# Tuning pass over the stick-breaking score matmuls, the opening activation-table load and the tensor engine's warm-up

A Trainium2 kernel in raw Bass, reviewed for correctness before it was run.

## The reference

~~~python
import math
import jax, jax.numpy as jnp
from jax import lax
import numpy as np
D_MODEL = 1024
BATCH = 1
SEQ = 512
DEPTH = 1
CHUNK = 64
D_MIX = D_MODEL
D_SSM = D_MIX // 2
D_ATT = D_MIX - D_SSM
SSM_GROUP = 16
N_SSM_GROUPS = D_SSM // SSM_GROUP
SSM_STATE = 64
HEAD_DIM = 64
N_HEADS = D_ATT // HEAD_DIM
LEFT_CHUNKS = 8
BAND = (LEFT_CHUNKS + 1) * CHUNK
MAX_REL = 128
D_FF = -(-8 * D_MODEL // (3 * 256)) * 256
D_IN = D_SSM + 3 * D_ATT
EPS = 1e-6
DT_MIN = 1e-3
DT_MAX = 1e-1
def rmsnorm(x, g):
    xf = x.astype(jnp.float32)
    y = xf * lax.rsqrt(jnp.mean(xf * xf, axis=-1, keepdims=True) + EPS)
    return (y * g.astype(jnp.float32)).astype(x.dtype)
def s5_mixer(u, lam_re, lam_im, log_dt, b_re, b_im, c_re, c_im, d_skip, w_glu, b_glu):
    bsz, seq, _ = u.shape
    f32 = jnp.float32
    uf = u.astype(f32).reshape(bsz, seq, N_SSM_GROUPS, SSM_GROUP)
    lam = lax.complex(lam_re.astype(f32), lam_im.astype(f32))
    dt = jnp.exp(log_dt.astype(f32))[:, None]
    lam_bar = jnp.exp(lam * dt)
    b_mat = lax.complex(b_re.astype(f32), b_im.astype(f32))
    b_bar = ((lam_bar - 1.0) / lam)[..., None] * b_mat
    bu = jnp.einsum('bsgh,gph->bsgp', uf.astype(jnp.complex64), b_bar)
    a = jnp.broadcast_to(lam_bar, bu.shape)
    def combine(left, right):
        a_l, b_l = left
        a_r, b_r = right
        return a_r * a_l, a_r * b_l + b_r
    _, states = lax.associative_scan(combine, (a, bu), axis=1)
    c_mat = lax.complex(c_re.astype(f32), c_im.astype(f32))
    y = jnp.einsum('bsgp,ghp->bsgh', states, c_mat).real + d_skip.astype(f32) * uf
    y = jax.nn.gelu(y.reshape(bsz, seq, D_SSM))
    y = y * jax.nn.sigmoid(y @ w_glu.astype(f32) + b_glu.astype(f32))
    return y.astype(u.dtype)
def chunked_attention(q, k, v, rel_bias):
    bsz, seq, _ = q.shape
    n_chunks = seq // CHUNK
    shp = (bsz, n_chunks, CHUNK, N_HEADS, HEAD_DIM)
    qc, kc, vc = q.reshape(shp), k.reshape(shp), v.reshape(shp)
    pad = ((0, 0), (LEFT_CHUNKS, 0), (0, 0), (0, 0), (0, 0))
    kp, vp = jnp.pad(kc, pad), jnp.pad(vc, pad)
    kb = jnp.concatenate([kp[:, j:j + n_chunks] for j in range(LEFT_CHUNKS + 1)], axis=2)
    vb = jnp.concatenate([vp[:, j:j + n_chunks] for j in range(LEFT_CHUNKS + 1)], axis=2)
    key_chunk = jnp.arange(n_chunks)[:, None] - LEFT_CHUNKS + (jnp.arange(BAND) // CHUNK)[None, :]
    valid = key_chunk >= 0
    rel = jnp.arange(BAND)[None, :] - LEFT_CHUNKS * CHUNK - jnp.arange(CHUNK)[:, None]
    idx = jnp.clip(rel, -MAX_REL, MAX_REL) + MAX_REL
    bias = rel_bias.astype(jnp.float32)[:, idx]
    scores = jnp.einsum('bnqhd,bnkhd->bhnqk', qc, kb).astype(jnp.float32) / math.sqrt(HEAD_DIM)
    scores = scores + bias[None, :, None, :, :]
    scores = jnp.where(valid[None, None, :, None, :], scores, -1e30)
    probs = jax.nn.softmax(scores, axis=-1)
    out = jnp.einsum('bhnqk,bnkhd->bnqhd', probs.astype(v.dtype), vb)
    return out.reshape(bsz, seq, D_ATT)
def first_inputs(seed: int = 0) -> dict:
    key = jax.random.key(seed)
    ks = jax.random.split(key, 24)
    f32 = jnp.float32
    L, G, P, H = DEPTH, N_SSM_GROUPS, SSM_STATE, SSM_GROUP
    def nrm(k, shape, scale):
        return jax.random.normal(k, shape, f32) * scale
    def gain(k, n):
        return 1.0 + 0.05 * jax.random.normal(k, (L, n), f32)
    lam_re = -0.5 + 0.01 * jax.random.normal(ks[3], (L, G, P), f32)
    lam_im = math.pi * jnp.arange(P, dtype=f32)[None, None, :] + 0.01 * jax.random.normal(ks[4], (L, G, P), f32)
    log_dt = jax.random.uniform(ks[5], (L, G), f32, math.log(DT_MIN), math.log(DT_MAX))
    return {
        "x": jax.random.normal(ks[0], (BATCH, SEQ, D_MODEL), f32),
        "norm_mix_g": gain(ks[1], D_MODEL),
        "w_in": nrm(ks[2], (L, D_MODEL, D_IN), D_MODEL ** -0.5),
        "ssm_lam_re": lam_re,
        "ssm_lam_im": lam_im,
        "ssm_log_dt": log_dt,
        "ssm_b_re": nrm(ks[6], (L, G, P, H), (2.0 * H) ** -0.5),
        "ssm_b_im": nrm(ks[7], (L, G, P, H), (2.0 * H) ** -0.5),
        "ssm_c_re": nrm(ks[8], (L, G, H, P), (2.0 * P) ** -0.5),
        "ssm_c_im": nrm(ks[9], (L, G, H, P), (2.0 * P) ** -0.5),
        "ssm_d": nrm(ks[10], (L, G, H), 1.0),
        "ssm_w_glu": nrm(ks[11], (L, D_SSM, D_SSM), D_SSM ** -0.5),
        "ssm_b_glu": nrm(ks[12], (L, D_SSM), 0.02),
        "attn_rel_bias": nrm(ks[13], (L, N_HEADS, 2 * MAX_REL + 1), 0.5),
        "norm_ssm_out_g": gain(ks[14], D_SSM),
        "norm_att_out_g": gain(ks[15], D_ATT),
        "w_out": nrm(ks[16], (L, D_MIX, D_MODEL), D_MIX ** -0.5),
        "norm_ffn_g": gain(ks[17], D_MODEL),
        "w_gate": nrm(ks[18], (L, D_MODEL, D_FF), D_MODEL ** -0.5),
        "w_up": nrm(ks[19], (L, D_MODEL, D_FF), D_MODEL ** -0.5),
        "w_down": nrm(ks[20], (L, D_FF, D_MODEL), D_FF ** -0.5),
        "norm_final_g": 1.0 + 0.05 * jax.random.normal(ks[21], (D_MODEL,), f32),
    }
def first_block(x, norm_mix_g, w_in, ssm_lam_re, ssm_lam_im, ssm_log_dt, ssm_b_re, ssm_b_im,
              ssm_c_re, ssm_c_im, ssm_d, ssm_w_glu, ssm_b_glu, attn_rel_bias,
              norm_ssm_out_g, norm_att_out_g, w_out, norm_ffn_g, w_gate, w_up, w_down,
              norm_final_g):
    for l in range(DEPTH):
        h = rmsnorm(x, norm_mix_g[l])
        proj = h @ w_in[l]
        u_ssm = proj[..., :D_SSM]
        q = proj[..., D_SSM:D_SSM + D_ATT]
        k = proj[..., D_SSM + D_ATT:D_SSM + 2 * D_ATT]
        v = proj[..., D_SSM + 2 * D_ATT:]
        y_ssm = s5_mixer(u_ssm, ssm_lam_re[l], ssm_lam_im[l], ssm_log_dt[l], ssm_b_re[l], ssm_b_im[l],
                         ssm_c_re[l], ssm_c_im[l], ssm_d[l], ssm_w_glu[l], ssm_b_glu[l])
        y_att = chunked_attention(q, k, v, attn_rel_bias[l])
        mixed = jnp.concatenate([rmsnorm(y_ssm, norm_ssm_out_g[l]),
                                 rmsnorm(y_att, norm_att_out_g[l])], axis=-1)
        x = x + mixed @ w_out[l]
        h2 = rmsnorm(x, norm_ffn_g[l])
        x = x + (jax.nn.silu(h2 @ w_gate[l]) * (h2 @ w_up[l])) @ w_down[l]
    return rmsnorm(x, norm_final_g)
DEPTH_2 = 4
N_MIXERS = 3
SB_HEAD_DIM = 128
SB_HEADS = D_MODEL // SB_HEAD_DIM
DIFF_HALF_DIM = 128
DIFF_HEADS = D_MODEL // (2 * DIFF_HALF_DIM)
MEM_HEAD_DIM = 64
MEM_HEADS = 4
MEM_LEN = 256
MEM_WIDTH = MEM_HEADS * MEM_HEAD_DIM
MIX_WIDTH = D_MODEL
IN_WIDTH = 3 * MIX_WIDTH + MEM_WIDTH
OUT_IN_WIDTH = MIX_WIDTH + MEM_WIDTH
CONV_WIDTH = 3
D_FF_2 = -(-8 * D_MODEL // (3 * 256)) * 256
BLOCK_Q = 128
N_DIFF = (DEPTH_2 + 1) // 3
N_CONV = DEPTH_2 // 3
NORM_EPS = 1e-6
HEAD_NORM_EPS = 1e-5
LAMBDA_STD = 0.1
def _rmsnorm(x, g, eps=NORM_EPS):
    xf = x.astype(jnp.float32)
    y = xf * lax.rsqrt(jnp.mean(xf * xf, axis=-1, keepdims=True) + eps)
    return (y * g.astype(jnp.float32)).astype(x.dtype)
def _heads(t, n_heads, d):
    b, s, _ = t.shape
    return t.reshape(b, s, n_heads, d).transpose(0, 2, 1, 3)
def _rev_cumsum(u):
    shp = u.shape
    nc = shp[-1] // BLOCK_Q
    uc = u.reshape(shp[:-1] + (nc, BLOCK_Q))
    r = jnp.arange(BLOCK_Q)
    tri = (r[:, None] >= r[None, :]).astype(u.dtype)
    within = jnp.einsum('...cj,js->...cs', uc, tri, precision=lax.Precision.HIGHEST)
    c = jnp.arange(nc)
    later = (c[:, None] > c[None, :]).astype(u.dtype)
    suffix = jnp.einsum('...k,kc->...c', within[..., 0], later,
                        precision=lax.Precision.HIGHEST)
    return (within + suffix[..., None]).reshape(shp)
def _stick_breaking(cols):
    b, seq, _ = cols.shape
    q = _heads(cols[..., :MIX_WIDTH], SB_HEADS, SB_HEAD_DIM) * (SB_HEAD_DIM ** -0.5)
    k = _heads(cols[..., MIX_WIDTH:2 * MIX_WIDTH], SB_HEADS, SB_HEAD_DIM)
    v = _heads(cols[..., 2 * MIX_WIDTH:], SB_HEADS, SB_HEAD_DIM)
    outs = []
    for i in range(seq // BLOCK_Q):
        end = (i + 1) * BLOCK_Q
        qb = q[:, :, i * BLOCK_Q:end]
        z = jnp.einsum('bhqd,bhkd->bhqk', qb, k[:, :, :end]).astype(jnp.float32)
        qpos = i * BLOCK_Q + jnp.arange(BLOCK_Q)
        mask = jnp.arange(end)[None, :] < qpos[:, None]
        u = jnp.where(mask, jax.nn.softplus(z), 0.0)
        a = jnp.where(mask, jnp.exp(z - _rev_cumsum(u)), 0.0)
        outs.append(jnp.einsum('bhqk,bhkd->bhqd', a.astype(v.dtype), v[:, :, :end]))
    o = jnp.concatenate(outs, axis=2)
    return o.transpose(0, 2, 1, 3).reshape(b, seq, MIX_WIDTH)
def _diff_attention(cols, lam_q1, lam_k1, lam_q2, lam_k2, g_head, layer_idx):
    b, seq, _ = cols.shape
    scale = DIFF_HALF_DIM ** -0.5
    qh = cols[..., :MIX_WIDTH].reshape(b, seq, DIFF_HEADS, 2, DIFF_HALF_DIM) * scale
    kh = cols[..., MIX_WIDTH:2 * MIX_WIDTH].reshape(b, seq, DIFF_HEADS, 2, DIFF_HALF_DIM)
    q1 = qh[..., 0, :].transpose(0, 2, 1, 3)
    q2 = qh[..., 1, :].transpose(0, 2, 1, 3)
    k1 = kh[..., 0, :].transpose(0, 2, 1, 3)
    k2 = kh[..., 1, :].transpose(0, 2, 1, 3)
    v = _heads(cols[..., 2 * MIX_WIDTH:], DIFF_HEADS, 2 * DIFF_HALF_DIM)
    lambda_init = 0.8 - 0.6 * math.exp(-0.3 * layer_idx)
    f32 = jnp.float32
    lam = (jnp.exp(jnp.sum(lam_q1.astype(f32) * lam_k1.astype(f32)))
           - jnp.exp(jnp.sum(lam_q2.astype(f32) * lam_k2.astype(f32))) + lambda_init)
    slopes = 2.0 ** (-8.0 * jnp.arange(1, DIFF_HEADS + 1, dtype=f32) / DIFF_HEADS)
    outs = []
    for i in range(seq // BLOCK_Q):
        end = (i + 1) * BLOCK_Q
        qpos = i * BLOCK_Q + jnp.arange(BLOCK_Q)
        dist = (qpos[:, None] - jnp.arange(end)[None, :]).astype(f32)
        mask = dist >= 0.0
        bias = -slopes[:, None, None] * dist
        def probs(qq, kk):
            s = jnp.einsum('bhqd,bhkd->bhqk', qq[:, :, i * BLOCK_Q:end],
                           kk[:, :, :end]).astype(f32) + bias
            return jax.nn.softmax(jnp.where(mask, s, -jnp.inf), axis=-1)
        a = probs(q1, k1) - lam * probs(q2, k2)
        outs.append(jnp.einsum('bhqk,bhkd->bhqd', a.astype(v.dtype), v[:, :, :end]))
    o = jnp.concatenate(outs, axis=2).transpose(0, 2, 1, 3)
    o = _rmsnorm(o, g_head, HEAD_NORM_EPS) * (1.0 - lambda_init)
    return o.reshape(b, seq, MIX_WIDTH)
def _short_conv(cols, conv_w):
    gate_b = cols[..., :MIX_WIDTH]
    gate_c = cols[..., MIX_WIDTH:2 * MIX_WIDTH]
    h = cols[..., 2 * MIX_WIDTH:]
    u = gate_c * h
    y = lax.conv_general_dilated(
        u, conv_w[:, None, :].astype(u.dtype),
        window_strides=(1,), padding=[(CONV_WIDTH - 1, 0)],
        dimension_numbers=('NWC', 'WIO', 'NWC'),
        feature_group_count=MIX_WIDTH)
    return gate_b * y
def _memory_attention(mq, mem_n, w_kv):
    b, seq, _ = mq.shape
    kv = mem_n @ w_kv
    km = kv[..., :MEM_WIDTH].reshape(b, MEM_LEN, MEM_HEADS, MEM_HEAD_DIM)
    vm = kv[..., MEM_WIDTH:].reshape(b, MEM_LEN, MEM_HEADS, MEM_HEAD_DIM)
    q = mq.reshape(b, seq, MEM_HEADS, MEM_HEAD_DIM)
    s = jnp.einsum('bshd,bmhd->bhsm', q, km).astype(jnp.float32) * MEM_HEAD_DIM ** -0.5
    p = jax.nn.softmax(s, axis=-1)
    o = jnp.einsum('bhsm,bmhd->bshd', p.astype(vm.dtype), vm)
    return o.reshape(b, seq, MEM_WIDTH)
def _swiglu(x, w_in, w_out):
    gu = x @ w_in
    return (jax.nn.silu(gu[..., :D_FF_2]) * gu[..., D_FF_2:]) @ w_out
def second_inputs(seed: int = 0) -> dict:
    key = jax.random.key(seed)
    ks = jax.random.split(key, 17)
    f32 = jnp.float32
    n = lambda k, shape, s: jax.random.normal(k, shape, f32) * s
    return {
        "x": n(ks[0], (BATCH, SEQ, D_MODEL), 1.0),
        "mem": n(ks[1], (BATCH, MEM_LEN, D_MODEL), 1.0),
        "g_mix": 1.0 + n(ks[2], (DEPTH_2, D_MODEL), 0.02),
        "w_in": n(ks[3], (DEPTH_2, D_MODEL, IN_WIDTH), D_MODEL ** -0.5),
        "w_mem_kv": n(ks[4], (DEPTH_2, D_MODEL, 2 * MEM_WIDTH), D_MODEL ** -0.5),
        "w_o": n(ks[5], (DEPTH_2, OUT_IN_WIDTH, D_MODEL), OUT_IN_WIDTH ** -0.5),
        "g_ffn": 1.0 + n(ks[6], (DEPTH_2, D_MODEL), 0.02),
        "w_ffn_in": n(ks[7], (DEPTH_2, D_MODEL, 2 * D_FF_2), D_MODEL ** -0.5),
        "w_ffn_out": n(ks[8], (DEPTH_2, D_FF_2, D_MODEL), D_FF_2 ** -0.5),
        "lam_q1": n(ks[9], (N_DIFF, DIFF_HALF_DIM), LAMBDA_STD),
        "lam_k1": n(ks[10], (N_DIFF, DIFF_HALF_DIM), LAMBDA_STD),
        "lam_q2": n(ks[11], (N_DIFF, DIFF_HALF_DIM), LAMBDA_STD),
        "lam_k2": n(ks[12], (N_DIFF, DIFF_HALF_DIM), LAMBDA_STD),
        "g_diff_head": 1.0 + n(ks[13], (N_DIFF, 2 * DIFF_HALF_DIM), 0.02),
        "conv_w": n(ks[14], (N_CONV, CONV_WIDTH, D_MODEL), CONV_WIDTH ** -0.5),
        "g_mem": 1.0 + n(ks[15], (D_MODEL,), 0.02),
        "g_final": 1.0 + n(ks[16], (D_MODEL,), 0.02),
    }
def second_block(x, mem, g_mix, w_in, w_mem_kv, w_o, g_ffn, w_ffn_in, w_ffn_out,
              lam_q1, lam_k1, lam_q2, lam_k2, g_diff_head, conv_w, g_mem, g_final):
    mem_n = _rmsnorm(mem, g_mem)
    for i in range(DEPTH_2):
        kind = i % N_MIXERS
        j = i // N_MIXERS
        hn = _rmsnorm(x, g_mix[i])
        proj = hn @ w_in[i]
        cols, mq = proj[..., :3 * MIX_WIDTH], proj[..., 3 * MIX_WIDTH:]
        if kind == 0:
            mix = _stick_breaking(cols)
        elif kind == 1:
            mix = _diff_attention(cols, lam_q1[j], lam_k1[j], lam_q2[j], lam_k2[j],
                                  g_diff_head[j], i)
        else:
            mix = _short_conv(cols, conv_w[j])
        mo = _memory_attention(mq, mem_n, w_mem_kv[i])
        x = x + jnp.concatenate([mix, mo], axis=-1) @ w_o[i]
        x = x + _swiglu(_rmsnorm(x, g_ffn[i]), w_ffn_in[i], w_ffn_out[i])
    return _rmsnorm(x, g_final)
def setup_inputs(seed=0):
    out = dict(first_inputs(seed))
    for name, value in second_inputs(seed + 1).items():
        if name != "x":
            out[name + "_2"] = value
    return out
def reference(
    x, norm_mix_g, w_in, ssm_lam_re, ssm_lam_im, ssm_log_dt, ssm_b_re, ssm_b_im, ssm_c_re,
    ssm_c_im, ssm_d, ssm_w_glu, ssm_b_glu, attn_rel_bias, norm_ssm_out_g, norm_att_out_g, w_out,
    norm_ffn_g, w_gate, w_up, w_down, norm_final_g, mem_2, g_mix_2, w_in_2, w_mem_kv_2, w_o_2,
    g_ffn_2, w_ffn_in_2, w_ffn_out_2, lam_q1_2, lam_k1_2, lam_q2_2, lam_k2_2, g_diff_head_2,
    conv_w_2, g_mem_2, g_final_2,
):
    x = first_block(
        x, norm_mix_g, w_in, ssm_lam_re, ssm_lam_im, ssm_log_dt, ssm_b_re, ssm_b_im, ssm_c_re,
        ssm_c_im, ssm_d, ssm_w_glu, ssm_b_glu, attn_rel_bias, norm_ssm_out_g, norm_att_out_g,
        w_out, norm_ffn_g, w_gate, w_up, w_down, norm_final_g,
    )
    return second_block(
        x, mem_2, g_mix_2, w_in_2, w_mem_kv_2, w_o_2, g_ffn_2, w_ffn_in_2, w_ffn_out_2,
        lam_q1_2, lam_k1_2, lam_q2_2, lam_k2_2, g_diff_head_2, conv_w_2, g_mem_2, g_final_2,
    )
_drawn_inputs = setup_inputs
def setup_inputs(seed=0):
    import zlib
    import numpy as np
    out = dict(_drawn_inputs(seed))
    spreads = {}
    factors = {'ssm_lam_re': 8.0,
     'ssm_b_glu': 6.737,
     'lam_k1_2': 8.0,
     'g_diff_head_2': 4.678,
     'g_mem_2': 8.0,
     'g_final_2': 2.741}
    for name, (base, spread) in spreads.items():
        noise = np.random.default_rng([zlib.crc32(name.encode()), seed]).standard_normal(out[name].shape)
        drawn = base * np.exp(spread * noise) if base else spread * noise
        out[name] = __import__('jax').numpy.asarray(drawn.astype(out[name].dtype))
    for name, factor in factors.items():
        out[name] = (out[name] * factor).astype(out[name].dtype)
    return out
~~~

## The kernel before

This version passed the check below.

Parts that the change does not touch are left out, as marked.

~~~python
import math
from contextlib import ExitStack
import concourse.bass as bass
from concourse import mybir
F32 = mybir.dt.float32
F32R = mybir.dt.float32r
ALU = mybir.AluOpType
ACT = mybir.ActivationFunctionType
AX = mybir.AxisListType
P = 128
T = 512
TT = T // P
D = 1024
KD = D // P
FF = 2816
KF = FF // P
DS = 512
GRP, HG, NS = 32, 16, 64
ST = GRP * NS // P
NH1, DH1 = 8, 64
MAXREL = 128
NL = 4
NH2, DH2 = 8, 128
MEM, MH, MD = 256, 4, 64
WIN2 = 3 * D + MH * MD
KO = (D + MH * MD) // P
BANK = 512
UNIT = 2048
NEG, BIG = -1e30, 3e38
EPS, HEPS = 1e-6, 1e-5
# ... lines 31 to 33 left out
U_KV = U_DN1 + 12
U_L0 = U_KV + 2 * NL
L_V, L_O, L_GU, L_DN = 9, 13, 21, 43
PER_LAYER = 55
UNITS = U_L0 + NL * PER_LAYER
ZK = {0: 0, 1: 512, 3: 896, 2: 1024}
ZQ = {0: 0, 2: 128, 3: 512, 1: 1024}
ZW = 1280
# ... lines 42 to 46 left out
C_SSM, C_ATT, C_BGLU, C_D, C_DIFF, C_LAM, C_END = 104, 108, 112, 116, 120, 122, 126
C_CONV = 126
# ... lines 49 to 59 left out
MZ, MTR, MPV = ([f + 2 * h for h in range(4)] for f in (8, 11, 12))
KZ = [20, 24, 28, 32, 36, 40, 47, 52]
KTURN = [23, 27, 31, 35, 39, 43, 51, 55]
KQK = [18, 22, 26, 30, 34, 38, 46, 50]
KPV = [25, 29, 33, 37, 41, 45, 53, 56]
DZ = [20, 28, 36, 48]
# ... lines 66 to 85 left out
def build(nc, A, out, ext_dram):
    with ExitStack() as ctx:
        sems = {}
        def S(name):
            if name not in sems:
                sems[name] = ctx.enter_context(nc.semaphore(name))
# ... lines 92 to 150 left out
        skew = nc.dram_tensor("bias_skew", (NH1, P, 640), F32, kind="Internal").ap()
        assert top[0] <= 229344, top[0]
        NC = T // 4
# ... lines 154 to 206 left out
        ps = ctx.enter_context(nc.psum_tensor("ps", [P, 8 * BANK], F32))
# ... lines 208 to 211 left out
        HALF = T // 2
        banks_of = ps[:, :].rearrange("p (b n) -> p b n", b=8)
        ABANK, BBANK, DBANK = (2, 5), (4, 7), (3, 6)
        FORM = {"A11": 0, "S1": 1, "A12": 2, "S2": 3, "S4": 4, "S3": 5, "A22": 6}
        STREAMED = 10
# ... lines 217 to 310 left out
        TMP = QKV2 + 24576
        rest = at("rest", TMP, [P, ZW + 8])
        stick = at("stick", TMP + 5152, [P, ZW])
        WIDE = ZK[3]
# ... lines 315 to 338 left out
        LAMBDA_INIT = 0.8 - 0.6 * math.exp(-0.3)
# ... lines 340 to 468 left out
        def _(pool):
# ... lines 470 to 497 left out
            RND = 1.5 * 2.0 ** 23
# ... lines 499 to 596 left out
        def _(act):
# ... lines 598 to 688 left out
                    sum_high("S1", p, form_hi)
                if j == 0 and not first:
                    act.wait_ge(acc_free, at_turn(i, 2, gc + 1))
                    a.activation(gs[:, :, :], gs[:, :, :], ACT.Silu).then_inc(silu_done, 1)
                if not first:
                    early()
                done(4)
                if not last:
                    act.wait_ge(unit_used, at_turn(i, 2, u0 + 2 + j))
                    odd_high(p, 1 - slot, 1 - j)
                    done(5)
                    summed(6)
                    sums_high(p)
            def swiglu(s, u0, gc, r, between=None):
                p = u0 % 2
                act.wait_ge(unit_used, u0)
                for t in range(KD):
                    a.activation(hg[:, t, :], x[:, t, :], ACT.Identity, scale=col(gain_col(r) + t)).then_inc(ffn_hi, 1)
                for k, t in enumerate((0, 2, 1, 3)):
                    if k == 2:
                        norm(r, 0)
                    act.wait_ge(sum_made, 64 * s + k + 1)
                    a.activation(th[t][:, :, :], traw[:, t, :, :], ACT.Copy).then_inc(ffn_hi, 1)
                act.wait_ge(unit_used, u0 + 1)
                raw_here(u0, 0, 2)
                corner_high("A11", p, p, form_hi)
                corner_high("A12", p, p, ffn_hi)
                act.wait_ge(sum_made, 64 * s + 5)
                sum_high("S1", p, form_hi)
                act.wait_ge(S("rstd_row"), r + 1)
                a.activation(rstd, bank(0), ACT.Copy, scale=-1.0).then_inc(rstd_ready, 1)
                a.activation(rs2[:, 1, :], bank(0), ACT.Copy).then_inc(S("rs2_ready"), 1)
                act.wait_ge(acc_free, gc + 1)
                a.activation(gs[:, :, :], gs[:, :, :], ACT.Silu).then_inc(silu_done, 1)
                act.wait_ge(sum_made, 64 * s + 6)
                sum_high("S2", p, ffn_hi)
                act.wait_ge(unit_used, u0 + 2)
                act.wait_ge(sum_made, 64 * s + 7)
                sum_high("S4", p, form_hi)
                corner_high("A22", p, p, form_hi)
                def turn(i):
                    for j in range(2):
                        seven(s, u0, gc, i, j)
                turn(0)
                act.wait_ge(acc_free, gc + 2)
                a.activation(a0h[:, :], actr[:, 0, :], ACT.Copy).then_inc(ffn_hi, 1)
                with act.Fori(1, STREAMED - 1) as i:
                    turn(i)
                turn(STREAMED - 1)
                act.wait_ge(product_done, 120 * s + 6 * 19 + 4)
                high_half(u0 + 22, 0, ffn_hi)
                act.wait_ge(form_lo, 80 * (s + 1))
                a.activation(ringh[0][:, 1, :], actr[:, 1, :], ACT.Copy).then_inc(ffn_hi, 1)
                high_half(u0 + 22, 1, hi_made)
                act.wait_ge(act_scaled, 6 * s + 1)
                a.activation(ringh[0][:, 2:4, :], actr[:, 2:4, :], ACT.Copy).then_inc(ffn_hi, 1)
                ahead(u0, 10, 2, 1)
                act_high(s, u0, 1)
                act.wait_ge(acc_free, gc + 21)
                a.activation(gs[:, :, :], gs[:, :, :], ACT.Silu).then_inc(silu_done, 1)
                for i in range(2):
                    for j in range(6):
                        d = 6 * i + j
                        if d == 11 and s:
                            residual(r + 1, range(4, 7))
                        if d == 4:
                            second_pass_high(s, u0)
                        else:
                            ahead(u0 + 22, i, 6, j)
                            if d + 2 < 12:
                                act_high(s, u0, d + 2)
                        if d == 11 and not s:
                            residual(r + 1, range(4, 7))
                        if between and i and j in (2, 4):
                            memory_high(range(4) if j == 2 else range(4, KD))
                        if s == NL and d == 9:
                            first_columns()
                    if i == 0:
                        if between:
                            between()
                        residual(r + 1, range(4))
                residual(r + 1, range(7, 8))
            act.wait_ge(S("gain_ready"), 1)
            def first_high(f):
                act.wait_ge(S("x_tr"), f + 1)
                a.activation(hh[:, f, :], bank((4, 5, 6, 7, 2, 3, 4, 5)[f]), ACT.Identity, scale=col(C_MIX1 + f)).then_inc(h_hi, 1)
            for f in range(2):
                first_high(f)
            act.wait_ge(S("half_loaded"), 16)
            a.activation(whi[:, 0, 0:UNIT // 2], raw[:, 0, 0:UNIT // 2], ACT.Copy).then_inc(S("half_hi"), 1)
            for f in range(2, 4):
                first_high(f)
            act.wait_ge(loaded[0], 16)
            a.activation(whi[:, 0, UNIT // 2:UNIT], raw[:, 0, UNIT // 2:UNIT], ACT.Copy).then_inc(hi_made, 1)
            act.wait_ge(S("ssp_ready"), 1)
            a.activation(ssp[:, 2, :], ssp[:, 2, :], ACT.Exp).then_inc(S("exp_ready"), 1)
            for f in range(4, 6):
                first_high(f)
            act.wait_ge(S("a_ready"), 1)
            a.activation(rmod[:, :], prep[:, 0, :], ACT.Exp).then_inc(S("exp_ready"), 1)
            for f in range(6, KD):
                first_high(f)
            high(1, 16, None)
            for part in range(3):
                act.wait_ge(S(f"x_part{part}"), 16 if part else 32)
            for t in range(TT):
                a.activation(xsq[:, :], xtok[:, t, :], ACT.Square, accum_out=sums[:, 0, t:t + 1]).then_inc(S("token_sq"), 1)
                act.wait_ge(S("token_sq"), t + 1)
            a.activation(sd[:, :], sums[:, 0, :], ACT.Sqrt, bias=epsc[:, :], scale=1.0 / D).then_inc(sd_ready, 1)
            def v_rows(u, ts):
                for t in ts:
                    src = bank(2 * (u % 2) + t // 2, 256, 256 * (t % 2))
                    e = a.activation(v1[:, t, 256 * (u % 2):256 * (u % 2) + 256], src, ACT.Copy, scale=rstdc[:, t:t + 1])
                e.then_inc(S("in_taken"), 1)
            def small_vectors():
                act.wait_ge(S("rows_tr"), 2)
                a.activation(cols[:, 8:C_END], bank(4, C_END - 8, 8), ACT.Copy).then_inc(S("cols_ready"), 1)
                a.activation(cols[:, C_CONV:C_CONV + 24], bank(4, 24, P), ACT.Copy).then_inc(S("cols_ready"), 1)
                a.activation(dcol[:, :], bank(4, ST, P + 32), ACT.Copy).then_inc(S("cols_ready"), 1)
                a.activation(gdiff[:, :], bank(4, 2, C_DIFF), ACT.Copy, scale=1.0 - LAMBDA_INIT).then_inc(S("cols_ready"), 1)
                for r in range(2):
                    src = bank(5 + r).rearrange("p (i g h) -> p i g h", i=ST, g=2)
                    for gi in range(2):
                        rows = slice(NS * gi, NS * gi + NS)
                        a.activation(cc[rows, r, :, :], src[rows, :, gi, :], ACT.Copy).then_inc(S("cols_ready"), 1)
            for u in range(7):
                if u < 5:
                    ahead(u)
                if u == 2:
                    small_vectors()
                if u == 6:
                    act.wait_ge(unit_used, 7)
                    v_rows(6, range(TT))
                if u == 3:
                    act.wait_ge(S("rows_tr"), 3)
                    for c in range(4):
                        src = bank(4 + c).rearrange("p (s i r) -> p i s r", s=4, i=4)
                        a.activation(utok[:, 4 * c:4 * c + 4, :, :], src, ACT.Copy).then_inc(S("utok_ready"), 1)
                if u == 4:
                    act.wait_ge(S("rows_tr"), 4)
                    a.activation(ut[:, :, :].rearrange("p i c -> p (i c)"), bank(4, 4 * BANK), ACT.Copy).then_inc(S("ut_ready"), 1)
                    for half in range(2):
                        if half:
                            ahead(5)
                        act.wait_ge(S("bl_tr"), half + 1)
                        act.wait_ge(S("ext_stored"), 16)
                        a.activation(bl[:, 8 * half:8 * half + 8, :, :].rearrange("p i r n -> p (i r n)"), bank(4, 4 * BANK),
                                     ACT.Copy).then_inc(S("bl_ready"), 1)
            def half_square(n, c):
                m = 4 * n + c
                if m >= 2:
                    act.wait_ge(S("hn_sum"), m - 1)
                a.activation(sqb[:, m % 2, :], (ya, yg)[n][:, c, :], ACT.Square).then_inc(S("hn_sq"), 1)
            def half_root(n):
                act.wait_ge(S("hn_ssum"), n + 1)
                a.activation(hrst[:, :], bank(4 * n), ACT.Sqrt, bias=epsc[:, :], scale=1.0 / DS).then_inc(S("hn_sd"), 1)
            def gelu(c):
                act.wait_ge(S("yg_ready"), c + 1)
                a.activation(yg[:, c, :], yg[:, c, :], ACT.Gelu_apprx_tanh).then_inc(S("gelu"), 1)
                act.wait_ge(S("gelu"), c + 1)
                act.wait_ge(S("ssm_y"), 4)
                a.activation(gh[:, c, :], yg[:, c, :], ACT.Copy).then_inc(S("gelu_hi"), 1)
            def tap_rows(half):
                act.wait_ge(S("k_added"), half + 1)
                taps = bank(4, 2 * BANK).rearrange("p (i n) -> p i n", i=8)
# ... lines 854 to 879 left out
            def exponentials(t):
                for i in range(4):
                    act.wait_ge(S("a1_s"), 4 * t + i + 1)
                    z = pbuf[t % 2][:, ZQ[i]:ZQ[i] + wq(i)]
                    a.activation(z, z, ACT.Exp, bias=mx[:, t % 2, i:i + 1], scale=-1.0,
                                 accum_out=sums[:, t % 2, i:i + 1]).then_inc(S("a1_exp"), 1)
            def scaled(t):
# ... lines 887 to 973 left out
            def memory_exp(l, h, src):
# ... lines 975 to 978 left out
                for i in range(4):
                    a.activation(mp[h % 2][:, i, :], src[:, MEM * i:MEM * (i + 1)], ACT.Exp, bias=ngm[:, h % 2, i:i + 1],
                                 scale=MD ** -0.5, accum_out=sums[:, h % 2, i:i + 1]).then_inc(S("m_exp"), 1)
            def memory_turned(l, h, b):
# ... lines 983 to 1035 left out
            def differential_slot(s):
                if s == DZ[0]:
                    act.wait_ge(S("d_lamsum"), 1)
                    a.activation(lam[:, 2:4], bank(3, 2), ACT.Exp).then_inc(S("d_lamexp"), 1)
                for c in range(2):
                    for hd in at_slot(DZ, s, 1 + c):
                        act.wait_ge(S("d_ngm"), 2 * hd + c + 1)
                        for i in range(4):
                            z = dp[c][:, ZQ[i]:ZQ[i] + wq(i)]
                            a.activation(z, z, ACT.Exp, bias=ngm[:, c, i:i + 1],
                                         accum_out=sums[:, c, i:i + 1]).then_inc(S("d_exp"), 1)
                for hd in at_slot(DZ, s, 5):
# ... lines 1048 to 1932 left out
        def _(pe):
# ... lines 1934 to 1961 left out
            XH, XL = (lambda k: hh[:, k, :]), (lambda k: hl[:, k, :])
            AH, AL = (lambda k: act2[:, k, 0, :]), (lambda k: act2[:, k, 1, :])
# ... lines 1964 to 1976 left out
            def first_turn(r, u0, b, nb):
# ... lines 1978 to 1983 left out
                for ks in (range(4), range(4, KD)):
                    e = feature_tiles((u0 + 1) % 2, lambda c: bank(b + 2 + c), XH, XL, ks=ks)[1]
                    if ks[0] == 0:
                        norm_row(r, nb)
                e.then_inc(unit_used, 1)
            def warm(n):
                for _ in range(n):
                    tr(bank(0, P), ident[:, :], ident[:, :])
            pe.wait_ge(const_ready, 1)
            warm(12)
            pe.wait_ge(S("x_part0"), 32)
            tr(bank(2, 8), rows_a[C_MIX1:C_MIX1 + 8, :], ident[0:8, 0:8]).then_inc(S("rows_tr"), 1)
            def x_tile(f):
                for t in range(TT):
                    e = tr(bank((4, 5, 6, 7, 2, 3, 4, 5)[f], P, P * t), xtok[:, t, P * f:P * f + P], ident[:, :])
                e.then_inc(S("x_tr"), 1)
            def inputs_to_states(n):
                for r in range(2):
                    for j in range(4):
                        i = 4 * n + j
                        e = mm(bank((6 if n else 4) + r, NC, NC * j), bl[:, i, r, :], ut[:, i, :], start=True, stop=True,
                               skip_group_check=True)
                e.then_inc(S("ssm_b"), 1)
            def turn_matrix(half):
                for j in range(16):
                    i, r = 8 * half + j // 2, j % 2
                    e = tr(bank(4 + j // 4, P, P * (j % 4)), bl_nat[:, i, r, :, :, :].rearrange("p s g h -> p (s g h)"), ident[:, :])
                e.then_inc(S("bl_tr"), 1)
            def tap_matrix(half):
                for j in range(8):
                    i = 8 * half + j
                    for r in range(2):
                        e = mm(bank(4 + j // 4, P, P * (j % 4)), bl_nat[:, i, r, :, :, :].rearrange("p s g h -> p (s g h)"),
                               cl[:, i, r, 0:4, :, :].rearrange("p s g h -> p (s g h)"), start=r == 0, stop=r == 1, skip_group_check=True)
                e.then_inc(S("k_mm"), 1)
            def between(u, c):
                if (u, c) == (1, 0):
                    pe.wait_ge(x_new, 5)
                    norm_row(0)
                if (u, c) == (2, 1):
                    pe.wait_ge(S("rows_ready"), 1)
                    pe.wait_ge(rstd_ready, 3)
                    pe.wait_ge(x_new, KD)
                    tr(bank(4, C_END), rows_a[0:C_END, :], ident[0:C_END, 0:C_END])
                    tr(bank(4, 24, P), rows_b[0:24, :], ident[0:24, 0:24])
                    tr(bank(4, ST, P + 32), rows_d[0:ST, :], ident[0:ST, 0:ST])
                    for r in range(2):
                        for g in range(4):
                            e = tr(bank(5 + r, P, P * g), craw[:, r, g, :, :].rearrange("p d s -> p (d s)"), ident[:, :])
                    e.then_inc(S("rows_tr"), 1)
                if (u, c) == (3, 1):
                    pe.wait_ge(acc_free, 2)
                    pe.wait_ge(S("cols_ready"), 8)
                    for g in range(4):
                        for s in range(4):
                            e = tr(bank(4 + g, P, P * (3 - s)), uf[:, g, NC * s:NC * s + NC], ident[:, :])
                    e.then_inc(S("rows_tr"), 1)
                if (u, c) == (4, 0):
                    pe.wait_ge(S("utok_ready"), 4)
                    for i in range(ST):
                        e = tr(bank(4 + i // 4, NC, NC * (i % 4)), utok[:, i, :, :].rearrange("p s r -> p (s r)"), ident[:, :])
                    e.then_inc(S("rows_tr"), 1)
                if (u, c) == (5, 0):
                    pe.wait_ge(S("ut_ready"), 1)
                    pe.wait_ge(S("bl_made"), 4)
                    turn_matrix(0)
                if (u, c) == (5, 1):
                    pe.wait_ge(S("bl_ready"), 1)
                    turn_matrix(1)
                if (u, c) == (6, 0):
                    pe.wait_ge(S("bl_ready"), 2)
                    inputs_to_states(0)
                    inputs_to_states(1)
                if (u, c) == (7, 0):
                    pe.wait_ge(S("first_spread"), 1)
                    pe.wait_ge(S("cl_ready"), 8)
                    pe.wait_ge(S("ssm_t"), 4)
                    tap_matrix(0)
            for f in range(4):
                if f == 2:
                    pe.wait_ge(S("x_part1"), 16)
                x_tile(f)
            warm(22)
            pe.wait_ge(S("half_lo"), 1)
            for k in range(KD):
                if k == 2:
                    pe.wait_ge(S("rows_s_ready"), 1)
                    for r in range(3):
                        e = tr(bank(3, ST, ST * r), rows_s[0:ST, r, :], ident[0:ST, 0:ST])
                    e.then_inc(S("ssp_tr"), 1)
                    pe.wait_ge(S("x_part2"), 16)
                    x_tile(4)
                    pe.wait_ge(S("ssp_ready"), 1)
                    x_tile(5)
                if k == 4:
                    unit_ready(0)
                    for f in (6, 7):
                        pe.wait_ge(x_new, f - 5)
                        x_tile(f)
                pe.wait_ge(h_ready, k + 1)
                for c in range(2):
                    w = slice(256 * k + P * c, 256 * k + P * c + P)
                    e = three(bank(c), whi[:, 0, w], wlo[:, 0, w], hh[:, k, :], hl[:, k, :], k == 0, k == KD - 1)
            e.then_inc(unit_used, 1)
            for u in range(1, 8):
                unit_ready(u)
                if u == 1:
                    pe.wait_ge(x_new, 4)
                else:
                    pe.wait_ge(acc_free, u - 1)
                for c in range(2):
                    if u < 6:
                        for k in range(KD):
                            w = slice(256 * k + P * c, 256 * k + P * c + P)
                            e = three(bank(2 * (u % 2) + c), whi[:, u % 2, w], wlo[:, u % 2, w], hh[:, k, :], hl[:, k, :], k == 0, k == KD - 1)
                    else:
                        for t in (2 * c, 2 * c + 1):
                            dst = ps[:, 2 * BANK * (u % 2) + 256 * t:2 * BANK * (u % 2) + 256 * t + 256]
                            for k in range(KD):
                                hs, ls = hh[:, k, P * t:P * t + P], hl[:, k, P * t:P * t + P]
                                w = slice(256 * k, 256 * k + 256)
                                mm(dst, hs, whi[:, u % 2, w], start=k == 0, stop=False, skip_group_check=True)
                                mm(dst, ls, whi[:, u % 2, w], start=False, stop=False, skip_group_check=True)
                                e = mm(dst, hs, wlo[:, u % 2, w], start=False, stop=k == KD - 1, skip_group_check=True)
                    if c:
                        e.then_inc(unit_used, 1)
                    elif u == 7:
                        e.then_inc(S("v_first"), 1)
                    between(u, c)
            pe.wait_ge(S("in_taken"), 2)
            def outputs(n):
                pe.wait_ge(S("ssm_t"), (14 * 2 + 4, 14 * 3 + 4, 14 * 3, 14 * 4)[n])
                pe.wait_ge(S("t_rows"), 4 if n < 2 else 8)
                if n >= 2:
                    pe.wait_ge(S("yg_ready"), n)
                pe.wait_ge(S("pool_set"), 29)
                for j in range(4):
                    i, dst = 4 * n + j, bank(6, P, P * j)
                    mm(dst, ut[:, i, :], tm[:, i, :], start=True, stop=False, skip_group_check=True)
                    for r in range(2):
                        e = mm(dst, st[r][:, n % 2, j, :], cl[:, i, r, 1:5, :, :].rearrange("p s g h -> p (s g h)"), start=False, stop=r == 1,
                               skip_group_check=True)
                e.then_inc(S("ssm_y"), 1)
            def outputs_turned(n):
                pe.wait_ge(S("ytok_ready"), n + 1)
                if n == 0:
                    pe.wait_ge(S("ssm_t"), 14 * 3 + 4)
                for t in range(4):
                    e = tr(bank(6 if n else 7, NC, NC * t), ytok[:, t, :], ident[:, :])
                e.then_inc(S("ssm_ytr"), 1)
            def values(f):
                pe.wait_ge(S("a1_pt"), 2 * f + 2)
                if f:
                    pe.wait_ge(S("ya_ready"), f)
                else:
                    pe.wait_ge(S("yg_ready"), 1)
                for j in range(4):
                    for r in range(2):
                        h = 2 * f + r
                        e = mm(ps[64 * r:64 * r + 64, 7 * BANK + P * j:8 * BANK], v1[:, j, DH1 * h:DH1 * h + DH1],
                               ptb[r][:, ZK[j]:ZK[j] + wk(j)], start=j == 0, stop=j == 3, skip_group_check=True)
                e.then_inc(S("a1_pv"), 1)
            def turned(h):
                if h:
                    pe.wait_ge(S("a1_pt"), h)
# ... lines 2149 to 2198 left out
            pe.wait_ge(S("a1_s"), 4 * NH1)
            warm(14)
            turned(7)
            warm(10)
            values(3)
            def half_ssum(n):
# ... lines 2205 to 2371 left out
            pe.wait_ge(S("kv_taken"), 2 * NL - 1)
            def memory_scores(l, m, b):
                f, a = divmod(m, 2)
                for i in range(2):
                    for r in range(2):
                        rows, t = slice(64 * r, 64 * r + 64), P * (2 * a + i)
                        e = mm(bank(b + r, MEM, MEM * i), mq[rows, f, t:t + P], km[rows, l, f, :], start=i == 0,
                               stop=True, skip_group_check=True)
                e.then_inc(S("m_z"), 1)
            def memory_turn(l, h, b):
                pe.wait_ge(S("m_p"), MH * l + h + 1)
                for j in range(2):
                    for i in range(4):
                        e = tr(bank(b + j, P, P * i), mp[h % 2][:, i, P * j:P * j + P], ident[:, :])
                e.then_inc(S("m_tr"), 1)
            def memory_values(l, m):
                f, a = divmod(m, 2)
                o = memory_bank(l, f) * BANK + 256 * a
                pe.wait_ge(S("m_pt"), MH * l + m + 1)
                for j in range(2):
                    for r in range(2):
                        h = 2 * f + r
                        e = mm(ps[64 * r:64 * r + 64, o:o + 256], vm[:, l, j, MD * h:MD * h + MD],
                               mt[:, j, 256 * r:256 * r + 256], start=j == 0, stop=j == 1, skip_group_check=True)
                e.then_inc(S("m_pv"), 1)
            def memory_step(n):
                if n % 2 == 0 and 4 <= n <= 10:
                    memory_values(2, (n - 4) // 2)
                if n % 2 == 0 and 2 <= n <= 8:
                    memory_scores(2, (n - 2) // 2, 4)
                if n % 2 and 3 <= n <= 9:
                    memory_turn(2, (n - 3) // 2, 4)
            def memory_slot(l, s):
                for h in at_slot(MPV, s):
                    if h == 0:
                        pe.wait_ge(acc_free, g_in(l) + 2)
                    memory_values(l, h)
                for h in at_slot(MZ, s):
                    if h:
                        pe.wait_ge(S("m_exp"), 4 * (MH * l + h))
                    else:
                        pe.wait_ge(acc_free, g_in(l) + 1)
                    memory_scores(l, h, 6)
                for h in at_slot(MTR, s):
                    if h:
                        pe.wait_ge(S("m_pt"), MH * l + h)
                    memory_turn(l, h, 0)
            def stick_slot(l, s):
                base, m0 = NH2 * (l // 3), 8 + 10 * l
                for h in at_slot(KPV, s):
                    pe.wait_ge(S("k_at"), 2 * (base + h + 1))
                    pe.wait_ge(S("k_al"), base + h + 1)
                    pe.wait_ge(S("v_lo"), (base + h) // 2 + 1)
                    if h:
                        pe.wait_ge(mix_ready, m0 + 2 + h)
                    pe.wait_ge(acc_free, g_in(l) + evicted(3 + 3 * (h // 2), 1))
                    for j in range(4):
                        dst, keys, c = bank(3, T - P * j, P * j), slice(ZK[j], ZK[j] + wk(j)), slice(P * (h % 2), P * (h % 2) + P)
                        if j < 2:
                            three(dst, v_hi[:, j, c], v_lo[:, j, c], sticks_hi[:, keys], sticks_lo[:, keys], j == 0, False)
                            continue
                        e = mm(dst, vp[h // 2 % 2][:, j, c], sticks_t[:, ZK[j] - WIDE:ZK[j] - WIDE + wk(j)],
                               start=False, stop=j == 3, skip_group_check=True)
                    e.then_inc(S("k_o"), 1)
                for h in at_slot(KTURN, s):
                    pe.wait_ge(S("k_step"), 9 * (base + h + 1))
                    for j in (0, 1, 3, 2):
                        for i in range(j, 4):
                            o = ZK[j] + P * (i - j)
                            e = tr(ps[:, o:o + P], stick[:, ZQ[i] + P * j:ZQ[i] + P * j + P], ident[:, :])
                    e.then_inc(S("k_tr"), 1)
                for h in at_slot(KZ, s):
                    if h:
                        pe.wait_ge(S("k_at"), 2 * (base + h))
                        pe.wait_ge(S("k_al"), base + h)
                    else:
                        pe.wait_ge(mix_ready, m0 + 2)
                    pe.wait_ge(acc_free, g_in(l) + evicted(2 + 3 * (h // 2), h % 2))
                    q, k = qp[h // 2 % 2], kp[h // 2 % 2]
                    pe.wait_ge(S("qk_lo"), 2 * (base + h + 1))
                    for i in (0, 2, 3, 1):
                        dst, rows = ps[:, ZQ[i]:ZQ[i] + wq(i)], slice(P * i, P * i + P)
                        if i > 1:
                            three(dst, qk_hi[:, 0, rows], qk_lo[:, 0, rows], qk_hi[:, 1, 0:wq(i)], qk_lo[:, 1, 0:wq(i)], i != 2, True)
                            continue
                        e = mm(dst, q[:, h % 2, rows], k[:, h % 2, 0:wq(i)], start=True, stop=True, skip_group_check=True)
                    e.then_inc(S("k_z"), 1)
            def differential_slot(m0, s):
                g0 = g_in(1)
                if s == DZ[0] - 1:
                    pe.wait_ge(S("d_lam"), 2)
                    pe.wait_ge(mix_ready, m0 + 1)
                    mm(bank(3, 2), ones[:, :], lam[:, 0:2], start=True, stop=True).then_inc(S("d_lamsum"), 1)
                for hd in at_slot(DZ, s, 7):
                    pe.wait_ge(S("d_sq"), 3 * (hd + 1))
                    if hd:
                        pe.wait_ge(S("d_sd"), hd)
                    else:
                        pe.wait_ge(S("d_lamexp"), 1)
                    mm(bank(3), ones[:, :], osq[0][:, :], start=True, stop=True).then_inc(S("d_ssum"), 1)
                for hd in at_slot(DZ, s, 6):
                    pe.wait_ge(S("d_pt"), hd + 1)
                    if hd:
                        pe.wait_ge(S("d_on"), 2 * hd)
                    pe.wait_ge(acc_free, g0 + evicted(3 + 3 * hd, 1))
                    for d in range(2):
                        for j in range(4):
                            e = mm(bank(6 + d, T - P * j, P * j), vp[hd % 2][:, j, P * d:P * d + P],
                                   dpt[:, ZK[j]:ZK[j] + wk(j)], start=j == 0, stop=j == 3, skip_group_check=True)
                    e.then_inc(S("d_pv"), 1)
                for hd in at_slot(DZ, s, 5):
                    pe.wait_ge(S("d_p"), 8 * (hd + 1))
                    for j in (0, 1, 3, 2):
                        for i in range(j, 4):
                            o = ZK[j] + P * (i - j)
                            e = tr(ps[:, o:o + P], dp[0][:, ZQ[i] + P * j:ZQ[i] + P * j + P], ident[:, :])
                    e.then_inc(S("d_tr"), 1)
                for c in range(2):
                    for hd in at_slot(DZ, s, c):
                        m = 2 * hd + c
                        if c:
                            pe.wait_ge(S("d_s"), 4 * m)
                        elif hd:
                            pe.wait_ge(S("d_pt"), hd)
                        else:
                            pe.wait_ge(mix_ready, m0 + 2)
                        pe.wait_ge(acc_free, g0 + evicted(2 + 3 * hd, c))
                        for i in (0, 2, 3, 1):
                            e = mm(ps[:, ZQ[i]:ZQ[i] + wq(i)], qp[hd % 2][:, c, P * i:P * i + P], kp[hd % 2][:, c, 0:wq(i)],
                                   start=i != 2, stop=True, skip_group_check=True)
                        e.then_inc(S("d_z"), 1)
            def slot_step(l, s):
                memory_slot(l, s)
                if l == 1:
                    differential_slot(8 + 10 * l, s)
                else:
                    stick_slot(l, s)
            def quarter(slot, stream, q):
                half = q // 2
                if stream == 2:
                    dst = bank(4 + half, 256, 256 * (q % 2))
                    for k in range(KD):
                        hs, ls = hh[:, k, P * q:P * q + P], hl[:, k, P * q:P * q + P]
                        w = slice(256 * k, 256 * k + 256)
                        mm(dst, hs, whi[:, slot, w], start=k == 0, stop=False, skip_group_check=True)
                        mm(dst, ls, whi[:, slot, w], start=False, stop=False, skip_group_check=True)
                        e = mm(dst, hs, wlo[:, slot, w], start=False, stop=k == KD - 1, skip_group_check=True)
                    return e
                for k in range(4 * (q % 2), 4 * (q % 2) + 4):
                    w = slice(256 * k + P * half, 256 * k + P * half + P)
                    e = three(bank(4 + half), whi[:, slot, w], wlo[:, slot, w], hh[:, k, :], hl[:, k, :], k == 0, k == KD - 1)
                return e
            for l in range(NL):
                u0, g0, m0, r = u_layer(l), g_in(l), 8 + 10 * l, 3 + 2 * l
                first_turn(r, u0, 0, 6)
                if l == 0:
                    pe.wait_ge(S("kv_taken"), 2 * NL)
                for n in range(2, L_O):
                    unit_ready(u0 + n)
                    if l == 2:
                        pe.wait_ge(acc_free, g0 + n - 1)
                        feature_tiles((u0 + n) % 2, lambda c: bank(2 * (n % 2) + c), XH, XL)[1].then_inc(unit_used, 1)
                        memory_step(n)
                        continue
                    for q in range(4):
# ... lines 2537 to 2598 left out
_INS = [
# ... lines 2600 to 2605 left out
def kernel(**inputs):
# ... lines 2607 to 2612 left out
    for name in _INS:
        a = _np.ascontiguousarray(inputs[name])
        arrays[f"in_{name}"] = a
        aps[name] = nc.dram_tensor(f"in_{name}", a.shape, _mybir.dt.from_np(a.dtype), kind="ExternalInput").ap()
    out = nc.dram_tensor("out_dram", (T, D), _mybir.dt.float32, kind="ExternalOutput").ap()
    ext_dram = nc.dram_tensor("bias_rows", (NH1, 640), _mybir.dt.float32, kind="Internal").ap()
# ... lines 2619 to 2622 left out
~~~

## The change

The change trims time in three places. It loads the exponential's activation table at the head of the scalar engine's stream, so that the load overlaps the first transfers. It also cuts the second run of warm-up transposes from 22 to 12. In the stick-breaking layers it moves the score tile of query rows 128 to 255 from a plain fp32 matmul to the three-product high/low form already used for rows 256 to 511, leaving only the first 128-row tile in plain fp32.

~~~diff
--- before.py
+++ after.py
@@ -767,8 +767,9 @@
                         if between:
                             between()
                         residual(r + 1, range(4))
                 residual(r + 1, range(7, 8))
+            a.preload_act_table(ACT.Exp)
             act.wait_ge(S("gain_ready"), 1)
             def first_high(f):
                 act.wait_ge(S("x_tr"), f + 1)
                 a.activation(hh[:, f, :], bank((4, 5, 6, 7, 2, 3, 4, 5)[f]), ACT.Identity, scale=col(C_MIX1 + f)).then_inc(h_hi, 1)
@@ -2062,9 +2063,9 @@
             for f in range(4):
                 if f == 2:
                     pe.wait_ge(S("x_part1"), 16)
                 x_tile(f)
-            warm(22)
+            warm(12)
             pe.wait_ge(S("half_lo"), 1)
             for k in range(KD):
                 if k == 2:
                     pe.wait_ge(S("rows_s_ready"), 1)
@@ -2450,9 +2451,9 @@
                     q, k = qp[h // 2 % 2], kp[h // 2 % 2]
                     pe.wait_ge(S("qk_lo"), 2 * (base + h + 1))
                     for i in (0, 2, 3, 1):
                         dst, rows = ps[:, ZQ[i]:ZQ[i] + wq(i)], slice(P * i, P * i + P)
-                        if i > 1:
+                        if i > 0:
                             three(dst, qk_hi[:, 0, rows], qk_lo[:, 0, rows], qk_hi[:, 1, 0:wq(i)], qk_lo[:, 1, 0:wq(i)], i != 2, True)
                             continue
                         e = mm(dst, q[:, h % 2, rows], k[:, h % 2, 0:wq(i)], start=True, stop=True, skip_group_check=True)
                     e.then_inc(S("k_z"), 1)
~~~

## The check

The check is the build for the chip, then a run in the instruction-level simulator with its race detector on. The run must end, and the outputs must be finite and agree with the reference within bounds. The ways it can end:

A. it passes
B. a data race: two accesses to the same memory (SBUF, PSUM or DRAM) that nothing orders, a PSUM bank conflict among them
C. a semaphore race: a wait that different increments can meet, or an increment or clear that is not ordered with a wait and can change what the wait sees
D. deadlock or hang: instructions wait on each other for ever, whether the build finds the cycle, the simulator stops, or the run times out
E. NaN or inf turns up in an output or on the way
F. wrong values: finite, but they differ from the reference by more than the check allows
G. a read of memory that was never written or still holds another tile's data, or an access out of bounds
H. the build refuses the kernel: no space, an operand or instruction that the hardware rules do not allow, or a check of the builder such as low-precision accumulation
I. the chip stops the program with an error

## The review, before the run

**Score matmuls in `stick_slot`, the least trusted place.** The loop is `for i in (0, 2, 3, 1)`, and after it comes `e.then_inc(S("k_z"), 1)`. Only the plain branch, `e = mm(...)`, binds `e`. The split branch calls `three(...)` without keeping its result and then runs `continue`.

Before the change, tiles 2 and 3 took the split branch. Tile 1 came last and was plain, so `e` was the last matmul of the slot. With `if i > 0`, tiles 2, 3 and 1 all take the split branch. `e` is still the matmul of `i == 0`, the first one issued.

So `k_z` rises when the first 128-column product finishes. Still to run are tile 2 (384 columns), tile 3 (512) and tile 1 (256), each as three products: nine matmuls in all, taking `wq(i)` as 128·(i+1), which the `ZQ` offsets imply. The count stays at one increment per head, so no wait starves and nothing hangs. The increment simply no longer covers the data.

**What the early increment exposes.** `ZQ` places tile 0 at columns 0–127 and tile 2 at 128–511, both in bank 0. Tile 3 fills bank 1, and tile 1 takes 256 columns of bank 2. The consumers' code is left out, but `k_z` is the only signal the tensor engine raises for these scores. A consumer released by it can read tile 2, 3 or 1 while the tensor engine has yet to write them.

Even a consumer that starts with tile 0 reads bank 0 on the partitions where tile 2 is being written. The Trainium skill's PSUM page says that two engines on the same bank and quadrant at once collide, even at disjoint columns. Program order on the tensor engine does not help, because the increment fires when its own instruction completes. The first stick-breaking head of layer 0 is enough to show this.

**Operands `qk_hi` and `qk_lo`.** There is one pair for all heads, refilled in the `KQK` slots (18, 22, …) around the `KZ` slots (20, 24, …). If the refill is gated on `k_z`, it can also overwrite operands the late matmuls still need. `pe.wait_ge(S("qk_lo"), 2 * (base + h + 1))` orders the fill before the use. The fill lines are not shown, so whether query rows 128–255 are split is open. If they were not, tile 1 would read stale or unwritten data, but that matmul is the last of the slot.

**PSUM flags.** Tile 1 gets `start` true from `i != 2` and is alone in bank 2. Tile 2 keeps `start` false and relies on tile 0 having cleared bank 0. Both are sound.

**Numerics.** The three-product form already serves rows 256–511, so tile 1 should lose little.

**The similar loop in `KPV`.** It also drops the result of `three`, but for `j < 2` only. `j = 3` is last and plain, so `k_o` sits on the last matmul. Safe.

**Warm-up.** `warm` transposes `ident` into bank 0 with no semaphore, and the same engine writes bank 0 next. Ten fewer transposes change only timing; `half_lo` still gates the first product.

**Table preload.** `a.preload_act_table(ACT.Exp)` touches no tensor and no semaphore. The first activations are Identity and Copy, and the ScalarE page of the Trainium skill lists copy and identity among the functions in every set. The remaining doubt is whether the builder accepts the call at that point.

**Deadlock.** Increments per head are unchanged for `k_z`, and no wait was added. Safe.

The early `k_z` leaves PSUM writes and reads on different engines with nothing between them. The race detector should report this before any output is compared.

Chances: A 2%, B 89%, C 1%, D 1%, E 1%, F 2%, G 2%, H 2%, I 0%.

Forecast: B

## The result

The version failed with a data race.

~~~text
PsumBankConflict: PSUM bank conflict (core 0): Activation READ(ps) and the earlier PE WRITE(ps) both use PSUM bank 0, partitions 0-31, and nothing orders them: the earlier instruction is PE instruction #4232 and engine Activation is only synchronized with PE instructions through #4229. Two engines may not access one 2048-byte PSUM bank within the same 32-partition quadrant at the same time, reads included and whether or not their bytes overlap (here partitions 0-127 on PE and 0-127 on Activation): the bank is one single-ported RAM per partition and the hardware does not arbitrate. On trn2 the NEFF runs to completion and NRT reports TRAINIUM_NC_ERROR_TYPE_PSUM_COLLISION (NRT_EXEC_COMPLETED_WITH_ERR, code 1004), a colliding read can return corrupted data and a colliding Activation or DVE write is mostly dropped; measured for every pairing of a PE write, an Activation read or write and a DVE read or write in one block, clean across quadrants and across banks. Order the two with a semaphore wait, or put them on different banks. (neuron-cc's scheduler fences such pairs, in a pass concourse does not run; Tile serializes the accesses to each PSUM bank.)
Prior Instruction I-11815 :  PE Matmult out=[dt.float32@ps_set+128:[[4096, 128], [1, 384]]] in=[dt.float32r@qk_hi_183_set+512:[[1024, 128], [1, 384]], dt.float32r@qk_lo_184_set+256:[[1024, 128], [1, 128]]] start_tensor_calc=False stop_tensor_calc=True tile_size=(128, 128) tile_position=(0, 0) 
Current Instruction I-2237 : ACT Activation wait:S[k_z]>=1 out=[dt.float32@rest_176_set:[[1288, 128], [1, 1280]]] in=[dt.float32@ps_set:[[4096, 128], [1, 1280]], 0, -1, 0] func=ActivationFunctionType.Sigmoid  update:S[k_sigmoid]++1
~~~

## The repair

A later version passed the same check. Against the failing version:

~~~diff
--- before.py
+++ after.py
@@ -2447,19 +2447,19 @@
                         pe.wait_ge(S("k_al"), base + h)
                     else:
                         pe.wait_ge(mix_ready, m0 + 2)
                     pe.wait_ge(acc_free, g_in(l) + evicted(2 + 3 * (h // 2), h % 2))
                     q, k = qp[h // 2 % 2], kp[h // 2 % 2]
                     pe.wait_ge(S("qk_lo"), 2 * (base + h + 1))
                     for i in (0, 2, 3, 1):
                         dst, rows = ps[:, ZQ[i]:ZQ[i] + wq(i)], slice(P * i, P * i + P)
                         if i > 0:
-                            three(dst, qk_hi[:, 0, rows], qk_lo[:, 0, rows], qk_hi[:, 1, 0:wq(i)], qk_lo[:, 1, 0:wq(i)], i != 2, True)
+                            e = three(dst, qk_hi[:, 0, rows], qk_lo[:, 0, rows], qk_hi[:, 1, 0:wq(i)], qk_lo[:, 1, 0:wq(i)], i != 2, True)
                             continue
                         e = mm(dst, q[:, h % 2, rows], k[:, h % 2, 0:wq(i)], start=True, stop=True, skip_group_check=True)
                     e.then_inc(S("k_z"), 1)
             def differential_slot(m0, s):
                 g0 = g_in(1)
                 if s == DZ[0] - 1:
                     pe.wait_ge(S("d_lam"), 2)
                     pe.wait_ge(mix_ready, m0 + 1)
                     mm(bank(3, 2), ones[:, :], lam[:, 0:2], start=True, stop=True).then_inc(S("d_lamsum"), 1)
~~~

## Why

**The fault.** In `stick_slot` the scores of one head are issued by `for i in (0, 2, 3, 1):`, and one increment follows the loop: `e.then_inc(S("k_z"), 1)`. The split branch in the failing version calls `three(dst, ...)` without keeping the result and then runs `continue`. Only `e = mm(dst, q[:, h % 2, rows], ...)` binds `e` here.

With the old test `if i > 1:`, tile 1 was plain and came last, so `e` was the last matmul issued and `k_z` covered every tile. With `if i > 0:`, tile 0 is the only plain tile and comes first. `e` stays bound to it while tiles 2, 3 and 1 are issued after it. `k_z` then says only that tile 0 is done.

**How the message comes about.** The reader is a Sigmoid activation with `wait:S[k_z]>=1`. Each head adds one to `k_z`, so this wait is met by the first head of the first stick-breaking layer. It reads `ps_set:[[4096, 128], [1, 1280]]`, that is all 1280 columns: 128 + 384 + 512 + 256 for tiles 0, 2, 3 and 1.

The earlier write goes to `ps_set+128` with 384 columns. That is tile 2, because `ZQ` puts it at 128 and the order 0, 2, 3, 1 leaves columns 128–511 to it. Its operands are `qk_hi` at +512, the key half, and `qk_lo` at +256, query rows 256–383. `start_tensor_calc=False` agrees with `i != 2`, though a later product of any tile would presumably show it too, and `stop_tensor_calc=True` fits the last product of that tile; the body of `three` is not shown.

The message gives this write as PE instruction #4232 and says the Activation engine is synchronized only through #4229. A distance of three fits tile 0 at #4229 and the three products of tile 2 after it. The print does not name #4229, so that is a reading of the numbers.

Tile 0 and tile 2 share bank 0 on all partitions. The activation may therefore read bank 0 while tile 2 is being written, which is the reported conflict. Tiles 3 and 1, in banks 1 and 2, lie in the same read and are no better ordered, but the message reports bank 0 only.

**The repair.** It changes one line: `e = three(dst, ...)`. After the loop `e` now belongs to tile 1, the last tile issued, so `k_z` rises after all the score products. Elsewhere the kernel uses `three` the same way, as in `e = three(bank(c), ...)` followed by `e.then_inc(unit_used, 1)`. The body of `three` is left out, but the repaired version passed with the race detector on, so its returned instruction covers the tile. This is a cure: the order the consumer relied on exists again, and no check was turned off.

**What has nothing to do with it.** `a.preload_act_table(ACT.Exp)`, `warm(12)` and the test `if i > 0:` all remain in the version that passed. So the split form of tile 1 is itself sound: its query rows are present in `qk_hi` and `qk_lo`, and the precision is enough for the check. In `KPV` the result of `three` is also dropped, but the plain `j == 3` matmul is last, and that code passed unchanged.

**Not settled.** No run shows whether the next fill of `qk_hi` and `qk_lo` was also exposed by the early `k_z`, and the fill's waits are left out. No run shows what values the early read would have returned.

## On a chip

It would very likely do harm: the activation could read bank 0 while the tensor engine writes it, and could read tiles 3 and 1 before their products land. The Trainium skill's PSUM page, like the tool message, says that such a collision is not arbitrated, that the run completes with status 1004, and that the colliding read can return wrong data. Whether the two overlap in time in this kernel was not run on a chip.

## The review in hindsight

The forecast was right in letter and cause. The deciding step was to ask which instruction `e` names when the loop ends: "With `if i > 0`, tiles 2, 3 and 1 all take the split branch. `e` is still the matmul of `i == 0`, the first one issued."

Laying the tiles out from `ZQ` then put tiles 0 and 2 together in bank 0, which is the bank in the message. The assumed width, `wq(i)` as 128·(i+1), is confirmed by the 384 columns of tile 2 and the 1280 columns of the read.

The review left open whether the consumer starts with tile 0 alone. The message shows that it reads all four tiles in one instruction, so every late tile was exposed. That consumer is in code left out above.

The doubt about rows 128–255 of `qk_hi` and `qk_lo` was fairly left open. The repaired version passed without touching their fill, which closes it.

## What to carry to other kernels

When a semaphore increment hangs on a variable that a loop rebinds, find which branch binds it last, in the order the loop really runs. A change that moves the last trip to another branch can leave the increment on an early instruction; the counts still match, so nothing hangs, but the data is no longer covered. Check which instruction the variable names after the last trip in loop order, and whether the completion of that instruction implies the completion of the earlier ones: matmuls on the tensor engine complete in program order, but DMAs do not complete in the order of issue.
